# A change to a kernel

A Trainium2 kernel in raw Bass. Each change is traced through the code before it is run; then its result is given, and at the end why.

## The inputs

From the reference program:

~~~python
D_MODEL = 1024
BATCH = 1
SEQ = 256
DEPTH = 2
D_GROUP = D_MODEL // 4
HEAD_DIM = 64
N_GROUP_HEADS = D_GROUP // HEAD_DIM
RWKV_LORA_DECAY = 64
RWKV_LORA_AAA = 64
RWKV_LORA_GATE = 128
RWKV_LN_EPS = 64e-5
DILATED_PATTERNS = ((128, 1), (512, 4), (2048, 16))
MLA_Q_RANK = D_MODEL // 4
MLA_KV_RANK = D_MODEL // 8
MLA_NOPE_DIM = 64
MLA_ROPE_DIM = 32
MLA_V_DIM = D_GROUP // N_GROUP_HEADS
HGRN_CHUNK = 16
D_FF = 2816
N_EXPERTS = 8
TOP_K = 2
D_FF_EXPERT = 3584
ROPE_THETA = 10000.0
RMS_EPS = 1e-6
ATTN_BLOCK = 128
NEG_INF = -1e30
RWKV_COLS = (D_GROUP, D_GROUP, D_GROUP, RWKV_LORA_DECAY, RWKV_LORA_AAA, RWKV_LORA_GATE)
N_RWKV_COLS = sum(RWKV_COLS)
N_DIL_COLS = 3 * D_GROUP
MLA_COLS = (MLA_Q_RANK, MLA_KV_RANK, MLA_ROPE_DIM)
N_MLA_COLS = sum(MLA_COLS)
N_HGRN_COLS = 4 * D_GROUP
MIXER_COLS = (N_RWKV_COLS, N_DIL_COLS, N_MLA_COLS, N_HGRN_COLS)
N_IN_COLS = sum(MIXER_COLS)
N_DENSE_LAYERS = (DEPTH + 1) // 2
N_MOE_LAYERS = DEPTH // 2
~~~

The reference program's inputs, by name, type and shape:

~~~text
x: float32 [1, 256, 1024]
positions: int32 [1, 256]
mix_norm: float32 [2, 1024]
w_in: float32 [2, 1024, 3232]
w_out: float32 [2, 1024, 1024]
rwkv_mu: float32 [2, 1024]
rwkv_w0: float32 [2, 256]
rwkv_w2: float32 [2, 64, 256]
rwkv_a0: float32 [2, 256]
rwkv_a2: float32 [2, 64, 256]
rwkv_g2: float32 [2, 128, 256]
rwkv_k_k: float32 [2, 256]
rwkv_k_a: float32 [2, 256]
rwkv_r_k: float32 [2, 256]
rwkv_ln_w: float32 [2, 256]
rwkv_ln_b: float32 [2, 256]
mla_q_norm: float32 [2, 256]
mla_w_uq: float32 [2, 256, 384]
mla_kv_norm: float32 [2, 128]
mla_w_ukv: float32 [2, 128, 512]
hgrn_lb_logits: float32 [2, 256]
hgrn_g_norm: float32 [2, 256]
ffn_norm: float32 [2, 1024]
ffn_w1: float32 [1, 1024, 2816]
ffn_w3: float32 [1, 1024, 2816]
ffn_w2: float32 [1, 2816, 1024]
moe_router: float32 [1, 1024, 8]
moe_w1: float32 [1, 8, 1024, 3584]
moe_w3: float32 [1, 8, 1024, 3584]
moe_w2: float32 [1, 8, 3584, 1024]
final_norm: float32 [1024]
~~~

## The kernel

This version passes the check below. Parts that the changes do not touch are left out, as marked.

~~~python
from contextlib import ExitStack
import numpy as np
import concourse.bass as bass
from concourse import mybir
F32 = mybir.dt.float32
F32R = mybir.dt.float32r
I32 = mybir.dt.int32
U32 = mybir.dt.uint32
BF16 = mybir.dt.bfloat16
ALU = mybir.AluOpType
ACT = mybir.ActivationFunctionType
AX = mybir.AxisListType
P = 128
D = 1024
T = 256
DEPTH = 2
KT = D // P
TT = T // P
G = D // 4
GT = G // P
# ... lines 21 to 27 left out
C = P
MAXJOBS = 16
# ... lines 30 to 35 left out
LEVELS = 7
# ... lines 37 to 40 left out
NU = len(UNITS)
# ... lines 42 to 45 left out
RING_M = 4
# ... lines 47 to 88 left out
        half = 1 << l
# ... lines 90 to 110 left out
def program(nc, A, out):
    ctx = ExitStack()
    with ctx:
        mixer = ExitStack()
        def sb(name, shape, dt=F32, where=ctx):
            return where.enter_context(nc.sbuf_tensor(name, shape, dt))
        def mx_sb(name, shape):
            return sb(name, shape, where=mixer)
        sems = {}
        def sem(name):
            if name not in sems:
                sems[name] = ctx.enter_context(nc.semaphore(name))
            return sems[name]
        ring = sb("ring", [P, RING_M, KT, T])
        const = sb("const", [P, NCONST])
        par = sb("par", [P, NPAR])
        omka = sb("omka", [P, DEPTH * GT])
        lbc = sb("lbc", [P, DEPTH * GT])
        omlb = sb("omlb", [P, DEPTH * GT])
        lora = sb("lora", [P, DEPTH, G])
        g2 = sb("g2", [P, DEPTH, G])
        wuq = sb("wuq", [P, 2, NH * UQ])
        wukv = sb("wukv", [P, NH, 2 * HD])
        router = sb("router", [P, KT, NE])
        trig = sb("trig", [P, 4, T])
        xT = sb("xT", [P, KT, T])
        hT = sb("hT", [P, KT, T])
        zeros = sb("zeros", [1, 640], BF16)
        tiny = sb("tiny", [P, 1])
        wide = sb("wide", [P, KT, T])
# ... lines 141 to 146 stand in the diff
        sg = mx_sb("sg", [P, T])
        rw = mx_sb("rw", [P, 10, GT, T])
        kap, bet, kha, rha = (mx_sb(n, [P, GT, T]) for n in ("kap", "bet", "kha", "rha"))
        st = mx_sb("st", [P, GT, HD])
# ... lines 151 to 156 left out
        ssb = mx_sb("ssb", [P, 3, 3 * P])
# ... lines 158 to 162 left out
        mh, ml = (sb(n, [P, 2, 4, T], F32R, projecting) for n in ("mh", "ml"))
# ... lines 164 to 166 left out
        vtok = mx_sb("vtok", [P, TT, G])
        btok = mx_sb("btok", [P, 2, G])
        rsol = mx_sb("rsol", [P, NH, HD])
        usol = mx_sb("usol", [P, TT, NH, HD])
        sh = wide
        yT = hT
# ... lines 173 to 184 left out
        ring2 = sb("ring2", [P, SLOTS - RING_M, KT, T])
        wh = sb("wh", [P, 3, 8 * T], F32R)
        wl = sb("wl", [P, 3, 8 * T], F32R)
        gh = sb("gh", [P, 2, T], F32R)
        gl = sb("gl", [P, 2, T], F32R)
# ... lines 190 to 203 stand in the diff
            return const[0:rows, at:at + n]
        def lvl(l):
            at = CCOL["lv"][0] + l * P
            return const[:, at:at + P]
        def prm(name, layer, j, lo=0, hi=P):
            at, n = PCOL[name]
            return par[lo:hi, at + layer * n + j:at + layer * n + j + 1]
        def over(ap, n):
            return ap.unsqueeze(1).broadcast_to([ap.shape[0], n, ap.shape[1]])
# ... lines 213 to 219 left out
            def settle(ins, sig=chain):
                ins.then_inc(sem(sig), 1)
                count[sig] = count.get(sig, 0) + 1
                eng.wait_ge(sem(sig), count[sig])
            return settle
        SUMS = [7] * (2 * DEPTH) + [0]
        def wait(eng, name, n):
            if not isinstance(n, int) or n > 0:
                eng.wait_ge(sem(name), n)
        def parity(slot):
            return 0 if slot in (*UP[0], DOWN[0]) else 1
        def slot_of(slot):
            return ring[:, slot] if slot < RING_M else ring2[:, slot - RING_M]
# ... lines 233 to 236 left out
        class Run:
            def __init__(self, pairs, moe, stages, items, before_pairs, loads):
                self.pairs, self.moe = pairs, moe
                self.stages, self.items, self.before_pairs = stages, items, before_pairs
                self.loads = loads
                self.parts = 1 if moe else 2
            def up(self, m, part):
                if isinstance(m, int) and m == 0:
                    return self.stages + part, part
                return self.stages + 3 * m - 1 + part, (2, 0)[part]
            def down(self, m, last=False):
                if last:
                    return self.stages + 3 * self.pairs - 1, 2
                return self.stages + 3 * m + 4, 1
            def load(self, slot, half_m):
                return 16 * (self.loads(slot) + half_m + 1)
            def item(self, m):
                return self.items + self.parts * m
            def last_split(self, slot):
                m = max(q for q in range(self.pairs) if q % 2 == parity(slot))
                return 1 + (self.down(m, m == self.pairs - 1)[0] if slot in DOWN else self.up(m, 1)[0])
        dense = Run(PAIRS_D, False, 0, 0, 0, lambda s: before(1, s))
        def job(j):
# ... lines 260 to 266 stand in the diff
            stage, buf = run.up(m, part)
            pe.wait_ge(sem("w_split"), stage + 1)
            if part == 0:
                wait(pe, "gated", run.item(m - 1))
            w = [b[:, buf].rearrange("p (k n) -> p k n", n=2 * T) for b in (wh, wl)]
            for item in range(run.parts):
                for kind in range(1 if run.moe else 2):
                    for k in range(4):
                        for n, (a, b) in enumerate(((0, 0), (0, 1), (1, 0))):
                            x = (xh, xl)[a][:, 4 * part + k]
                            kw = {"start": part == kind == k == n == 0, "stop": part == 1 and k == 3 and n == 2,
                                  "skip_group_check": True}
                            if run.moe:
                                ins = nc.tensor.matmul(up_bank(run, par, 0)[:], x[:, 0:C], w[b][:, k], **kw)
# ... lines 281 to 285 left out
        def pe_turn_gated(pe, run, m):
            if run.moe:
                pe.wait_ge(sem("gated"), run.item(m) + 1)
                pe.wait_ge(sem("g_split"), run.before_pairs + m)
# ... lines 290 to 296 stand in the diff
            w = [b[:, buf].rearrange("p (a n) -> p a n", a=2) for b in (wh, wl)]
            for o in range(2 if run.moe else KT):
                for a in range(2):
# ... lines 300 to 306 stand in the diff
                                                   start=False, stop=False, skip_group_check=True)
# ... lines 308 to 320 stand in the diff
            if n % 2:
                step(n, 1)
        def zero_acc(banks_):
            for b in banks_:
                nc.tensor.matmul(bank[b][:], zeros[:, 0:P], zeros[:, P:P + 512], start=True, stop=True)
        def split_high(act, stage, buf, src, split):
            wait(act, "stage_used", stage - 2)
            for slot, n in src[1]:
                act.wait_ge(sem(f"w_ready{slot}"), n)
# ... lines 330 to 335 left out
        def splitter(eng, fn, run):
            def up(m, half_m, par, part):
                slots = UP[par]
                src = (ring[:, slots[0]:slots[0] + 2] if slots[0] < RING_M else ring2[:])[:, :, 4 * part:4 * part + 4]
                fn(eng, *run.up(m, part), (src, [(s, run.load(s, half_m)) for s in slots]),
                   lambda w: w.rearrange("p (k a n) -> p a k n", a=2, n=T))
            def down(m, half_m, par, last=False):
                s = DOWN[par]
                fn(eng, *run.down(m, last), (slot_of(s).rearrange("p a t -> p (a t)"), [(s, run.load(s, half_m))]),
# ... lines 345 to 348 left out
        def act_silu(act, run, m, par):
            for item in range(run.parts):
                act.wait_ge(sem("stage_used"), run.up(m, 1)[0] + 1)
                wait(act, "gated", run.item(m - 1) + item + 1)
                nc.scalar.activation(silu[:, item], up_bank(run, par, item)[:, 0:T], ACT.Silu, bias=cst("zero")
                                     ).then_inc(sem("silu_done"), 1)
        def act_gated_high(act, run, m):
# ... lines 356 to 362 left out
            wait(act, "stage_used", prev)
# ... lines 364 to 376 left out
        def act_steps(act, run):
            up, down = act_split(act, run)
            def step(m, half_m, half_next, par):
                act_gated_high(act, run, m - 1)
                up(m + 1, half_next, 1 - par, 0)
                act_silu(act, run, m, par)
                up(m + 1, half_next, 1 - par, 1)
                down(m, half_m, par)
# ... lines 385 to 390 left out
        def dve_gate(dve, run, m, par):
            for item in range(run.parts):
                dve.wait_ge(sem("silu_done"), run.item(m) + item + 1)
                wait(dve, "g_split", run.before_pairs + m)
# ... lines 395 to 408 left out
        def dve_steps(dve, run):
            up, down = splitter(dve, split_low, run)
            def step(m, half_m, half_next, par):
                dve_gated_low(dve, run, m - 1)
                up(m + 1, half_next, 1 - par, 0)
                dve_gate(dve, run, m, par)
                up(m + 1, half_next, 1 - par, 1)
                down(m, half_m, par)
# ... lines 417 to 431 left out
        def act_split_x(act, norm, halves=(0, 1)):
            for half in halves:
                hv = slice(4 * half, 4 * half + 4)
                if norm is not None:
                    act.wait_ge(sem("hT_ready"), norm * KT + 4 * half + 4)
                nc.scalar.activation(xh[:, hv], hT[:, hv], ACT.Copy).then_inc(sem("x_high"), 1)
# ... lines 438 to 462 left out
        def act_unit_split(act, layer, u, part):
            slot, n = u % RING_M, unit_columns(u)
            act.wait_ge(sem(f"w_ready{slot}"), 16 * (before(2 * layer, slot) + u // RING_M + 1))
            wait(act, ("half_used", "unit_used")[part], layer * LU + u)
            nc.scalar.activation(mh[:, part, :, 0:n], ring[:, slot, 4 * part:4 * part + 4, 0:n], ACT.Copy
                                 ).then_inc(sem("unit_high"), 1)
        def dve_unit_split(dve, layer, u, part):
            slot, n = u % RING_M, unit_columns(u)
            dve.wait_ge(sem("unit_high"), 2 * (layer * LU + u) + part + 1)
            nc.vector.tensor_tensor(ml[:, part, :, 0:n], ring[:, slot, 4 * part:4 * part + 4, 0:n],
                                    mh[:, part, :, 0:n].bitcast(F32), ALU.subtract).then_inc(sem("unit_split"), 1)
        def pe_unit_half(pe, layer, u, part, o, lhs_is_weight):
            pe.wait_ge(sem("unit_split"), 2 * (layer * LU + u) + part + 1)
            groups = unit_columns(u) // P if lhs_is_weight else TT
            for c in range(groups):
                for k in range(4):
                    for n, (a, b) in enumerate(((0, 0), (0, 1), (1, 0))):
                        x, w = (xh, xl)[a][:, 4 * part + k], (mh, ml)[b][:, part, k]
                        l, r = (w[:, c * P:(c + 1) * P], x) if lhs_is_weight else (x[:, c * P:(c + 1) * P], w)
                        ins = nc.tensor.matmul(o[:, c * T:(c + 1) * T], l, r, start=part == c == k == n == 0,
                                               stop=part == 1 and k == 3 and n == 2, skip_group_check=True)
# ... lines 484 to 486 left out
        for _n, _w in (("logit", 16), ("top", 16), ("idx", 16), ("oh1", 16), ("oh2", 16), ("sel", 16), ("e", 2),
                       ("gate", 4), ("slot", 4), ("pos", 16), ("cnt", 8), ("blk", 8), ("cum", 8), ("start", 8),
                       ("tmp", 16), ("job", MAXJOBS + 2)):
# ... lines 490 to 492 left out
        def R(name, i=0, n=None):
            at, w = rtc[name]
            return rt[:, at + i:at + (w if n is None else i + n)]
        def choice(name):
            return R(name).rearrange("p (t i) -> p i t", i=2)
        def jobs_of(eng):
            eng.wait_ge(sem("jobs_ready"), 1)
# ... lines 500 to 505 stand in the diff
            pe.wait_ge(sem("router_in"), 16)
            for k in range(KT):
                pe.wait_ge(sem("hT_ready"), 3 * KT + k + 1)
                for tt in range(TT):
                    ins = nc.tensor.matmul(bank[6][:, tt * NE:(tt + 1) * NE], hT[:, k, tt * P:(tt + 1) * P], router[:, k],
                                           start=k == tt == 0, stop=k == KT - 1, skip_group_check=True)
            ins.then_inc(sem("logits_ready"), 1)
            for b in range(4):
                for k in range(2):
                    for tt in range(TT):
                        turn(bank[b][:, tt * T + k * P:tt * T + (k + 1) * P], hT[:, 2 * b + k, tt * P:(tt + 1) * P],
                             sig="h_turned" if k and tt else None)
            pe.wait_ge(sem("sel_ready"), 1)
            mm(bank[7][:, 0:NE], cst("ups"), R("sel", 0, NE))
            mm(bank[7][:, NE:2 * NE], cst("ups"), R("sel", NE, NE), True, False)
# ... lines 521 to 551 stand in the diff
            pe_steps(pe, run)
            n_jobs = jobs_of(pe)
            with pe.Fori(1, n_jobs) as j:
# ... lines 555 to 579 stand in the diff
                for half in range(2):
                    act.wait_ge(sem("gathered"), 2 * j + half + 1)
# ... lines 582 to 592 stand in the diff
            gathered(0)
            act_start(act, job(0))
            act_steps(act, job(0))
            n_jobs = jobs_of(act)
            with act.Fori(1, n_jobs) as j:
                run, nxt = job(j - 1), job(j)
                up, down = act_split(act, nxt)
                act_end_a(act, run)
                up(0, 0, 0, 0)
# ... lines 602 to 608 stand in the diff
                act_steps(act, nxt)
            j = last_job(act)
# ... lines 611 to 621 stand in the diff
            settle(nc.vector.tensor_copy(R("logit"), bank[6][:, 0:TT * NE]))
            for tt in range(TT):
                settle(nc.vector.max(R("top", tt * 8, 8), R("logit", tt * NE, NE)))
                settle(nc.vector.max_index(idx[:, tt * 8:(tt + 1) * 8], R("top", tt * 8, 8), R("logit", tt * NE, NE)))
            settle(nc.vector.tensor_copy(R("idx"), idx[:]))
            for tt in range(TT):
                ts(R("oh1", tt * NE, NE), iota8, R("idx", tt * 8, 1), None, ALU.is_equal)
                ts(R("oh2", tt * NE, NE), iota8, R("idx", tt * 8 + 1, 1), None, ALU.is_equal)
                tt_(R("e", tt, 1), R("top", tt * 8 + 1, 1), R("top", tt * 8, 1), ALU.subtract,
                    "gate_logit" if tt else "dve_chain")
            tt_(R("sel"), R("oh1"), R("oh2"), ALU.add, "sel_ready")
            def gates():
                dve.wait_ge(sem("gate_exp"), 1)
                ts(choice("gate")[:, 0], R("e"), 1.0, None, ALU.add)
                recip(choice("gate")[:, 0], choice("gate")[:, 0])
                tt_(choice("gate")[:, 1], choice("gate")[:, 0], R("e"), ALU.mult, "gates_ready")
# ... lines 638 to 641 left out
            ts(R("blk", 0, 1), R("cnt", 0, 1), -1.0, None, ALU.is_gt)
            ts(R("blk", 1, NE - 1), R("cnt", 1, NE - 1), 0.0, None, ALU.is_gt)
            for b in range(1, -(-T // C)):
                stt(R("blk"), R("cnt"), float(b * C), R("blk"), ALU.is_gt, ALU.add)
            settle(nc.vector.tensor_tensor_scan(R("cum"), cst("ones")[:, 0:NE], R("blk"), 0.0, ALU.mult, ALU.add))
            tt_(R("start"), R("cum"), R("blk"), ALU.subtract)
            ts(R("start"), R("start"), float(C), None, ALU.mult)
            def by_tile(name):
                return R(name).rearrange("p (t e) -> p t e", e=NE)
            tt_(by_tile("pos"), by_tile("pos"), R("start").unsqueeze(1).broadcast_to([P, TT, NE]), ALU.add)
# ... lines 652 to 680 stand in the diff
            for e in range(1, NE):
                stt(R("job", 0, MAXJOBS), iota16, R("cum", e, 1), R("job", 0, MAXJOBS), ALU.is_ge, ALU.add)
            settle(nc.vector.tensor_copy(R("job", MAXJOBS, 1), R("cum", NE - 1, 1)))
            ts(R("job", MAXJOBS + 1, 1), R("cum", NE - 1, 1), -1.0, None, ALU.add)
# ... lines 685 to 691 stand in the diff
                run, nxt = job(j - 1), job(j)
                up, down = splitter(dve, split_low, nxt)
                dve_end_a(dve, run)
                up(0, 0, 0, 0)
                dve_gated_low(dve, run, last)
                gathered(j)
                up(0, 0, 0, 1)
# ... lines 699 to 731 stand in the diff
                sp.dma_start(dst, src).then_inc(sem(f"w_ready{slot}"), 16)
            def columns(slot, w, at, n):
                load(slot, ring[:, slot, :, 0:n], w[:, at:at + n].rearrange("(k p) n -> p k n", p=P))
            def mixer_unit(layer, u):
                if u < NU:
                    columns(u % RING_M, A["w_in"][layer], UNITS[u][0], UNITS[u][1])
                else:
                    columns(u % RING_M, A["w_out"][layer], (u - NU) * T, T)
            def rows(slot, w, at):
                load(slot, ring[:, slot].rearrange("p (a b) t -> p a (b t)", a=2),
                     w[at:at + 2 * P, :].rearrange("(a p) d -> p a d", p=P))
            def sp_ffn(run, w1, w3, w2, row13, row2, after_mixer):
                def free(slot, first, n):
                    if first and after_mixer:
                        last = last_unit(slot) if slot < RING_M else NU
                        sp.wait_ge(sem("unit_used"), (after_mixer - 1) * LU + last + 1)
                    else:
                        sp.wait_ge(sem("w_split"), run.stages + n)
                def up(m, par, first, n):
                    for slot, w in zip(UP[par], (w1, w3)):
                        free(slot, first, n)
                        load(slot, slot_of(slot), w[bass.ds(row13, D), bass.ds(m * T, T)].rearrange("(k p) n -> p k n", p=P))
                def down(m, par, first, n):
                    free(DOWN[par], first, n)
                    load(DOWN[par], slot_of(DOWN[par]).rearrange("p (a b) t -> p a (b t)", a=2),
                         w2[bass.ds(row2 + m * T, T), :].rearrange("(a p) d -> p a d", p=P))
# ... lines 758 to 772 left out
            sp.dma_start(const[:, 0:NFIRST], A["const"][:, 0:NFIRST]).then_inc(sem("first_in"), 16)
            for b in range(4):
                sp.dma_start(proj[:, 0:KT].rearrange("p (a b) t -> p a (b t)", a=TT)[:, :, b * T:(b + 1) * T],
                             A["x"][0].rearrange("(a p) d -> p a d", p=P)[:, :, b * T:(b + 1) * T]
                             ).then_inc(sem(f"x_in{b}"), 16)
            for layer in range(DEPTH):
                for u in range(LU):
                    slot = u % RING_M
                    if u >= RING_M:
                        sp.wait_ge(sem("unit_used"), layer * LU + u - RING_M + 1)
                    elif layer:
                        sp.wait_ge(sem("w_split"), dense.last_split(slot))
                    mixer_unit(layer, u)
                    if layer == 0 and u == 1:
                        sp.dma_start(const[:, NFIRST:NCONST], A["const"][:, NFIRST:NCONST]).then_inc(sem("const_in"), 16)
                if layer == 0:
                    sp_ffn(dense, A["ffn_w1"][0], A["ffn_w3"][0], A["ffn_w2"][0], 0, 0, 1)
            w1, w3 = (A[n][0].rearrange("e d f -> (e d) f") for n in ("moe_w1", "moe_w3"))
            w2 = A["moe_w2"][0].rearrange("e f d -> (e f) d")
            sp_ffn(job(0), w1, w3, w2, 0, 0, 2)
            n_jobs = jobs_of(sp)
# ... lines 794 to 803 stand in the diff
            pool.dma_start(posi, A["positions"].broadcast_to([P, T])).then_inc(sem("pos_in"), 16)
            pool.wait_ge(sem("w_ready2"), 16)
            pool.dma_start(lora[0:HD], A["rwkv_w2"].rearrange("l r g -> r l g")).then_inc(sem("lora_in"), 16)
            pool.dma_start(lora[HD:P], A["rwkv_a2"].rearrange("l r g -> r l g")).then_inc(sem("lora_in"), 16)
            pool.dma_start(g2[:], A["rwkv_g2"].rearrange("l r g -> r l g")).then_inc(sem("lora_in"), 16)
            pool.dma_start(router[:], A["moe_router"][0].rearrange("(k p) e -> p k e", p=P)
                           ).then_inc(sem("router_in"), 16)
            def mla_weights(layer):
                pool.dma_start(wuq[:], A["mla_w_uq"][layer].rearrange("(k p) n -> p k n", p=P)
                               ).then_inc(sem("mla_w_in"), 16)
                pool.dma_start(wukv[:].rearrange("p h n -> p (h n)"), A["mla_w_ukv"][layer]
# ... lines 815 to 817 left out
            for layer in range(DEPTH):
# ... lines 819 to 836 left out
                for l in range(LEVELS + 1):
# ... lines 838 to 853 left out
                    nxt = hend[:, GT * T - 2 * nb:GT * T - nb]
                    e1 = ev[:, :, 0:1].broadcast_to([P, nb, half])
                    e2 = ev[:, :, 1:2].broadcast_to([P, nb, half])
                    settle(nc.gpsimd.tensor_tensor(qn[:, :, 1], qo[:, :, 1], e1, ALU.mult))
                    settle(nc.gpsimd.tensor_copy(qn[:, :, 0], qo[:, :, 0]))
                    settle(nc.gpsimd.tensor_tensor(kn[:, :, 0], ko[:, :, 0], e2, ALU.mult))
# ... lines 860 to 865 stand in the diff
                        if l > 1:
                            pool.wait_ge(sem("mx_ready"), 12 * layer + 2 * (l - 2) + half + 1)
                        hv = slice(4 * half, 4 * half + 4)
                        settle(nc.gpsimd.tensor_tensor(mtm[:, hv], atm[:, hv], over(lvl(l), 4), ALU.mult), "level_masked")
            pool_moe(pool)
        @block.tensor
        def _(pe):
            def mm(o, l, r, start=True, stop=True, sig=None):
                ins = nc.tensor.matmul(o, l, r, start=start, stop=stop)
                if sig:
                    ins.then_inc(sem(sig), 1)
            def turn(o, i, rows=P, sig=None):
                ins = nc.tensor.transpose(o, i, cst("id")[0:rows, 0:rows])
                if sig:
                    ins.then_inc(sem(sig), 1)
            def norm_part(n, q):
                pe.wait_ge(sem("sq_ready"), NO * n + q + 1)
                for k in (2 * q, 2 * q + 1):
                    mm(bank[SUMS[n]][:, 0:T], cst("ones"), wide[:, k], k == 0, k == KT - 1,
                       "ss_ready" if k == KT - 1 else None)
            def norm(n):
                for q in range(NO):
                    norm_part(n, q)
            pe.wait_ge(sem("first_in"), 16)
            xr = proj[:, 0:KT].rearrange("p (a b) t -> p a (b t)", a=TT)
            for b in range(4):
                pe.wait_ge(sem(f"x_in{b}"), 16)
                for k in range(2):
                    for tt in range(TT):
                        turn(bank[b][:, k * T + tt * P:k * T + (tt + 1) * P],
                             xr[:, tt, (2 * b + k) * P:(2 * b + k + 1) * P],
                             sig="x_turned" if k == 1 and tt == TT - 1 else None)
            def unit(layer, u, parts=(0, 1)):
                slot, b = u % RING_M, u % 2
# ... lines 900 to 920 left out
            for layer in range(DEPTH):
# ... lines 922 to 1042 left out
                pe.wait_ge(sem("xit_ready"), nth(2 * LEVELS, 1))
# ... lines 1044 to 1047 left out
                for l in range(1, LEVELS):
                    last = l == LEVELS - 1
                    for half in range(2):
                        pe.wait_ge(sem("level_masked"), nth(2 * (LEVELS - 1), 2 * (l - 1) + half))
# ... lines 1052 to 1059 left out
                        pe.wait_ge(sem("xit_ready"), nth(2 * LEVELS, 2 * (l - 1) + half))
# ... lines 1061 to 1119 left out
                pe.wait_ge(sem("xit_ready"), nth(2 * LEVELS, 2 * LEVELS - 1))
# ... lines 1121 to 1153 left out
                mm(bank[2][:], cst("blk"), ysb[:].rearrange("p a t -> p (a t)"), sig="mean_ready")
                for n in range(2 * NH):
                    attend(n)
                    if n == 0:
                        pe.wait_ge(sem("yc_ready"), nth(1))
                        pe.wait_ge(sem("ysq_ready"), nth(1))
                        mm(bank[2][:], cst("blk"), mtm[:, 0:4].rearrange("p a t -> p (a t)"), sig="var_ready")
# ... lines 1161 to 1170 left out
                            sem(("half_used", "unit_used")[part]), 1)
                    if u > NU:
                        norm_part(2 * layer + 1, u - NU - 1)
                norm_part(2 * layer + 1, NO - 1)
# ... lines 1175 to 1186 stand in the diff
            def f(o, i, func, sig="act_chain", scale=1.0, bias=None, accum=None):
                if bias is None and func != ACT.Copy:
                    bias = cst("zero", o.shape[0])
                kw = {"scale": scale}
                if bias is not None:
                    kw["bias"] = bias
                if accum is not None:
                    kw["accum_out"] = accum
                settle(nc.scalar.activation(o, i, func, **kw), sig)
            def copy(o, i, sig="act_chain"):
                settle(nc.scalar.copy(o, i), sig)
            def flat(a):
                return a.rearrange("p a t -> p (a t)")
            def square(n, q):
                act_sq = slice(2 * q, 2 * q + 2)
                f(flat(wide[:, act_sq]), flat(xT[:, act_sq]), ACT.Square, "sq_ready")
            def root(n):
                f(tiny[:], cst("zero"), ACT.Sqrt)
                act.wait_ge(sem("ss_ready"), n + 1)
                f(rstd[:, 0], bank[SUMS[n]][:, 0:T], ACT.Sqrt, "std_ready", 1.0 / D, cst("eps_rms"))
            def norm(n, beside):
                if n:
                    for q in range(NO):
                        act.wait_ge(sem("xT_ready"), NO * (n - 1) + q + 1)
                        square(n, q)
                beside()
                root(n)
            act.dma_start(par[:], A["par"]).then_inc(sem("par_in"), 16)
# ... lines 1215 to 1219 left out
            for layer in range(DEPTH):
# ... lines 1221 to 1314 left out
                def softmax(n):
# ... lines 1316 to 1318 left out
                    f(ssb[:, b, P:3 * P], ssb[:, b, P:3 * P], ACT.Exp, "exp_ready", bias=mx[:, b, 1:2],
                      accum=den[:, b, 1:2])
# ... lines 1321 to 1344 left out
                f(flat(mtm[:, 0:4]), flat(ysb[:]), ACT.Square, "ysq_ready")
                act.wait_ge(sem("var_ready"), nth(1))
                f(flat(mtm[:, 4:8]), bank[2][:], ACT.Sqrt, "var_used", 1.0 / HD, cst("eps_ln"))
# ... lines 1348 to 1361 left out
                for q in range(NO):
# ... lines 1363 to 1366 left out
                    square(n, q)
                    if q == 2:
                        up(0, 0, 0, 0)
                root(n)
                up(0, 0, 0, 1)
                if layer == 0:
                    act_split_x(act, 1)
# ... lines 1374 to 1385 stand in the diff
            def tt_(o, a, b, op, sig="dve_chain"):
                settle(nc.vector.tensor_tensor(o, a, b, op), sig)
            def ts(o, a, s1, s2, op0, op1=ALU.bypass, sig="dve_chain"):
                settle(nc.vector.tensor_scalar(o, a, s1, s2, op0, op1), sig)
            def stt(o, a, s, b, op0, op1, sig="dve_chain"):
                settle(nc.vector.scalar_tensor_tensor(o, a, s, b, op0, op1), sig)
            def recip(o, a, sig="dve_chain"):
                settle(nc.vector.reciprocal(o, a), sig)
# ... lines 1394 to 1398 left out
            def norm(n, name, layer):
                dve.wait_ge(sem("std_ready"), n + 1)
                recip(rstd[:, 1], rstd[:, 0])
                for k in range(KT):
                    nc.vector.scalar_tensor_tensor(hT[:, k], xT[:, k], prm(name, layer, k), rstd[:, 1], ALU.mult, ALU.mult
                                                   ).then_inc(sem("hT_ready"), 1)
# ... lines 1405 to 1407 left out
            def angle(i):
# ... lines 1409 to 1413 left out
                ts(ang, rtmp[:, 1], cst(name), None, ALU.mult)
# ... lines 1415 to 1425 left out
            for layer in range(DEPTH):
# ... lines 1427 to 1615 left out
                for u in range(NO):
# ... lines 1617 to 1621 left out
                    tt_(flat(xT[:, 2 * u:2 * u + 2]), flat(xT[:, 2 * u:2 * u + 2]), bank[2 + u][:], ALU.add, "xT_ready")
                norm(2 * layer + 1, "ffn_norm", layer)
                if layer == 0:
                    dve_split_x(dve, x_before(0, 2))
                up(0, 0, 0, 1)
                up(1, 0, 1, 0)
# ... lines 1628 to 1636 stand in the diff
def kernel(**inputs):
    import concourse.bacc as bacc
    from concourse.bass_utils import run_bass_kernel_spmd
    nc = bacc.Bacc("TRN2", target_bir_lowering=False, num_devices=1)
# ... lines 1641 to 1643 left out
    aps = {n[3:]: nc.dram_tensor(n, a.shape, mybir.dt.from_np(a.dtype), kind="ExternalInput").ap()
           for n, a in arrays.items()}
    out = nc.dram_tensor("out", (1, T, D), F32, kind="ExternalOutput").ap()
# ... lines 1647 to 1649 left out
~~~

## The check

Each version is built for the chip and then run in the instruction-level simulator with its race detector on. The run must end, and the outputs must be finite and agree with the reference within bounds. A version can fail by a data race, a semaphore race, a deadlock, NaN or inf, wrong values, a read of memory that it has not written, or a refusal by the build. The simulator fills memory that was never written with NaN and refuses most reads of bytes that still belong to an earlier tile.

## Change 1, to the kernel above

~~~diff
--- before.py
+++ after.py
@@ -141,6 +141,8 @@
         rstd = sb("rstd", [P, 2, T])
         xh = sb("xh", [P, KT, T], F32R)
         xl = sb("xl", [P, KT, T], F32R)
+        xrow = sb("xrow", [P, D])
+        job_x, job_y = (nc.dram_tensor(n, (MAXJOBS * C, D), F32).ap() for n in ("job_x", "job_y"))
         proj = mx_sb("proj", [P, 26, T])
         diff = mx_sb("diff", [P, GT, T])
         tw = mx_sb("tw", [HD, T])
@@ -190,14 +192,12 @@
         silu = sb("silu", [P, 2, T])
         gate = sb("gate", [P, 2, T])
         yj = sb("yj", [P, D])
-        sel = sb("sel", [P, TT, C])
-        selg = sb("selg", [P, TT, C])
-        selt = sb("selt", [P, TT, C])
-        hit = sb("hit", [P, 2, TT, C])
-        pgt = sb("pgt", [P, T])
+        fin = sb("fin", [P, D])
         rt = sb("rt", [P, T])
         jt = sb("jt", [P, 2 * MAXJOBS], I32)
         idx = sb("idx", [P, 16], U32)
+        sidx = sb("sidx", [P, 2 * TT], U32)
+        ssq = sb("ssq", [P, TT])
         bank = [ctx.enter_context(nc.psum_tensor(f"bank{i}", [P, 512], F32)) for i in range(8)]
         def cst(name, rows=P):
             at, n = CCOL[name]
@@ -260,7 +260,6 @@
             return Run(PAIRS_E, True, 3 * PAIRS_D + 3 * PAIRS_E * j, 2 * PAIRS_D + PAIRS_E * j,
                        PAIRS_D + PAIRS_E * j, lambda s: before(3, s) + PAIRS_E // 2 * j)
         TURNS = 4
-        SCATTER = (2, 3, 5, 6)
         def up_bank(run, par, item):
             return bank[par if run.moe else 6 * par + item]
         def pe_up(pe, run, m, par, part):
@@ -290,7 +289,7 @@
                 for a in range(2):
                     ins = nc.tensor.transpose(bank[TURNS][:, a * P:(a + 1) * P], gate[:, 0, a * P:(a + 1) * P], cst("id"))
                 ins.then_inc(sem("g_turned"), 1)
-        def pe_down(pe, run, m, last=False):
+        def pe_down(pe, run, m, last=False, first=False):
             stage, buf = run.down(m, last)
             pe.wait_ge(sem("w_split"), stage + 1)
             pe.wait_ge(sem("g_split"), run.before_pairs + m + 1)
@@ -300,7 +299,8 @@
                     for g, b in ((gh, 0), (gh, 1), (gl, 0)):
                         if run.moe:
                             ins = nc.tensor.matmul(bank[2 + o][:], g[:, a, 0:C], w[b][:, a, o * 512:(o + 1) * 512],
-                                                   start=False, stop=False, skip_group_check=True)
+                                                   start=first and a == 0 and g is gh and b == 0, stop=False,
+                                                   skip_group_check=True)
                         else:
                             ins = nc.tensor.matmul(bank[2 + o // 2][:, o % 2 * T:(o % 2 + 1) * T],
                                                    w[b][:, a, o * P:(o + 1) * P], g[:, a],
@@ -308,13 +308,21 @@
                 if last and not run.moe and o % 2 and o < KT - 1:
                     ins.then_inc(sem("acc_ready"), 1)
             ins.then_inc(sem("stage_used"), 1)
-        def pe_steps(pe, run):
-            def step(m, par):
+        def pe_steps(pe, run, j=0):
+            def step(m, par, first=False):
                 pe_up(pe, run, m, par, 0)
                 pe_turn_gated(pe, run, m - 1)
                 pe_up(pe, run, m, par, 1)
-                pe_down(pe, run, m - 1)
+                if first:
+                    wait(pe, "acc_copied", 2 * j)
+                pe_down(pe, run, m - 1, first=first)
             n = run.pairs - 1
+            if run.moe:
+                step(1, 1, True)
+                with pe.Fori(0, n // 2) as i:
+                    step(2 * i + 2, 0)
+                    step(2 * i + 3, 1)
+                return
             with pe.Fori(0, n // 2) as i:
                 step(2 * i + 1, 1)
                 step(2 * i + 2, 0)
@@ -500,6 +508,10 @@
             return eng.value_load(jt[0:1, MAXJOBS:MAXJOBS + 1], min_val=1, max_val=MAXJOBS - 1)
         def last_job(eng):
             return eng.value_load(jt[0:1, MAXJOBS + 1:MAXJOBS + 2], min_val=0, max_val=MAXJOBS - 2)
+        def xtok():
+            return hT[:].rearrange("p (a b) t -> p a (b t)", a=TT)
+        def yrow(tt, i):
+            return ring[:, 2 * tt + i].rearrange("p a t -> p (a t)")[:, 0:D]
         def hrows():
             return wide[:].rearrange("p (a b) t -> p a (b t)", a=TT)
         def pe_moe(pe, mm, turn):
@@ -521,31 +533,23 @@
             mm(bank[7][:, NE:2 * NE], cst("ones"), R("sel", 0, NE), False, True)
             mm(bank[7][:, 2 * NE:3 * NE], cst("ones"), R("sel", 0, NE), True, False)
             mm(bank[7][:, 2 * NE:3 * NE], cst("ones"), R("sel", NE, NE), False, True, "pos_ready")
-            pe.wait_ge(sem("h_copied"), 4)
+            for b in range(4):
+                pe.wait_ge(sem("h_copied"), b + 1)
+                for k in range(2):
+                    for tt in range(TT):
+                        turn(bank[b][:, tt * T + k * P:tt * T + (k + 1) * P], xT[:, 2 * b + k, tt * P:(tt + 1) * P],
+                             sig="xm_turned" if k and tt else None)
             def gather(j):
-                pe.wait_ge(sem("sel_built"), j + 1)
+                pe.wait_ge(sem("x_loaded"), 16 * j + 16)
                 for half in range(2):
                     for d in range(4):
-                        for tt in range(TT):
-                            k = 4 * half + d
-                            mm(bank[5 + half][:, d * C:(d + 1) * C], hrows()[:, tt, k * P:(k + 1) * P], sel[:, tt],
-                               tt == 0, tt == 1, "gathered" if d == 3 and tt else None)
-            def turn_gates(j):
-                pe.wait_ge(sem("selg_built"), j + 1)
-                for tt in range(TT):
-                    turn(bank[7][:, tt * P:(tt + 1) * P], selg[:, tt], sig="gates_turned" if tt else None)
-            def scatter(j):
-                pe.wait_ge(sem("gates_copied"), j + 1)
-                pe.wait_ge(sem("acc_copied"), 2 * j + 2)
-                for b in range(4):
-                    for k in range(2):
-                        dt = 2 * b + k
-                        mm(bank[SCATTER[b]][:, k * T:(k + 1) * T], yj[:, dt * P:(dt + 1) * P], pgt[:],
-                           sig="scattered" if k else None)
+                        k = 4 * half + d
+                        turn(bank[5 + half][:, d * C:(d + 1) * C], xrow[:, k * P:(k + 1) * P],
+                             sig="gathered" if d == 3 else None)
             last = PAIRS_E - 1
             gather(0)
-            zero_acc((2, 3))
             run = job(0)
+            pe.wait_ge(sem("xm_copied"), 4)
             pe.wait_ge(sem("x_split"), x_before(1, 2) + 2)
             pe_up(pe, run, 0, 0, 0)
             pe_up(pe, run, 0, 0, 1)
@@ -555,25 +559,22 @@
                 run, nxt = job(j - 1), job(j)
                 pe_turn_gated(pe, run, last)
                 gather(j)
-                turn_gates(j - 1)
                 pe_down(pe, run, last, True)
                 pe.wait_ge(sem("x_split"), x_before(1, 2) + 2 * j + 2)
                 pe_up(pe, nxt, 0, 0, 0)
                 pe_up(pe, nxt, 0, 0, 1)
-                scatter(j - 1)
-                pe.wait_ge(sem("scatter_added"), 4 * (j - 1) + 2)
-                zero_acc((2, 3))
-                pe_steps(pe, nxt)
+                pe_steps(pe, nxt, j)
             j = last_job(pe)
             run = job(j)
             pe_turn_gated(pe, run, last)
-            turn_gates(j)
             pe_down(pe, run, last, True)
-            scatter(j)
-        def act_moe(act, copy, f, square):
+        def act_moe(act, copy, f):
             for b in range(4):
                 act.wait_ge(sem("h_turned"), b + 1)
                 copy(hrows()[:, :, b * T:(b + 1) * T], bank[b][:].rearrange("p (a t) -> p a t", a=TT), "h_copied")
+            for b in range(4):
+                act.wait_ge(sem("xm_turned"), b + 1)
+                copy(xtok()[:, :, b * T:(b + 1) * T], bank[b][:].rearrange("p (a t) -> p a t", a=TT), "xm_copied")
             act.wait_ge(sem("gate_logit"), 1)
             f(R("e"), R("e"), ACT.Exp, "gate_exp")
             def gathered(j):
@@ -582,11 +583,9 @@
                     nc.scalar.activation(xh[:, 4 * half:4 * half + 4, 0:C],
                                          bank[5 + half][:].rearrange("p (k c) -> p k c", c=C), ACT.Copy
                                          ).then_inc(sem("x_high"), 1)
-            def gates(j):
-                act.wait_ge(sem("gates_turned"), j + 1)
-                nc.scalar.copy(pgt[:], bank[7][:, 0:T]).then_inc(sem("gates_copied"), 1)
             def acc(j):
                 act.wait_ge(sem("stage_used"), job(j).down(0, True)[0] + 1)
+                act.wait_ge(sem("y_stored"), 16 * j + 16)
                 for half in range(2):
                     nc.scalar.copy(yj[:, half * 512:(half + 1) * 512], bank[2 + half][:]).then_inc(sem("acc_copied"), 1)
             last = PAIRS_E - 1
@@ -602,7 +601,6 @@
                 act_gated_high(act, run, last)
                 gathered(j)
                 up(0, 0, 0, 1)
-                gates(j - 1)
                 acc(j - 1)
                 up(1, 0, 1, 0)
                 act_start(act, nxt)
@@ -611,11 +609,11 @@
             run = job(j)
             act_end_a(act, run)
             act_gated_high(act, run, last)
-            gates(j)
             acc(j)
-            for b in range(4):
-                act.wait_ge(sem("scatter_added"), 4 * j + b + 1)
-                square(2 * DEPTH, b)
+            for tt in range(TT):
+                act.wait_ge(sem("rows_added"), tt + 1)
+                f(hrows()[:, tt], xtok()[:, tt], ACT.Square, accum=ssq[:, tt:tt + 1])
+                f(ssq[:, tt:tt + 1], ssq[:, tt:tt + 1], ACT.Sqrt, "row_std", 1.0 / D, cst("eps_rms"))
         def dve_moe(dve, settle, tt_, ts, stt, recip):
             iota8 = cst("iota")[:, 0:NE]
             dve.wait_ge(sem("logits_ready"), 1)
@@ -652,29 +650,14 @@
             for i, oh in enumerate(("oh1", "oh2")):
                 tt_(R("tmp"), R(oh), R("pos"), ALU.mult)
                 settle(nc.vector.tensor_reduce(choice("slot")[:, i], by_tile("tmp"), AX.X, ALU.add))
+            settle(nc.vector.tensor_copy(sidx[:], R("slot")), "slots_ready")
             def gathered(j):
                 for half in range(2):
                     dve.wait_ge(sem("x_high"), x_before(1, 2) + 2 * j + half + 1)
                     hv = slice(4 * half, 4 * half + 4)
                     nc.vector.tensor_tensor(xl[:, hv, 0:C], bank[5 + half][:].rearrange("p (k c) -> p k c", c=C),
                                             xh[:, hv, 0:C].bitcast(F32), ALU.subtract).then_inc(sem("x_split"), 1)
-            def scattered(j):
-                for b in range(4):
-                    dve.wait_ge(sem("scattered"), 4 * j + b + 1)
-                    x = xT[:, 2 * b:2 * b + 2].rearrange("p a t -> p (a t)")
-                    nc.vector.tensor_tensor(x, x, bank[SCATTER[b]][:], ALU.add).then_inc(sem("scatter_added"), 1)
-                dve.wait_ge(sem("scatter_added"), 4 * j + 4)
-            def compare_slots(j):
-                wait(dve, "slots_compared", 3 * j)
-                wait(dve, "selg_built", j)
-                for i in range(2):
-                    nc.vector.tensor_tensor(hit[:, i], cst("iota").unsqueeze(1).broadcast_to([P, TT, C]),
-                                            choice("slot")[:, i].unsqueeze(2).broadcast_to([P, TT, C]), ALU.is_equal
-                                            ).then_inc(sem("slots_compared"), 1)
-                dve.wait_ge(sem("slots_compared"), 3 * j + 2)
-                nc.vector.tensor_scalar(R("slot"), R("slot"), -float(C), None, ALU.add).then_inc(sem("slots_compared"), 1)
             last = PAIRS_E - 1
-            compare_slots(0)
             gates()
             iota16 = cst("iota")[:, 0:MAXJOBS]
             ts(R("job", 0, MAXJOBS), iota16, R("cum", 0, 1), None, ALU.is_ge)
@@ -685,7 +668,6 @@
             settle(nc.vector.tensor_copy(jt[:, 0:MAXJOBS + 2], R("job")), "jobs_ready")
             gathered(0)
             dve_start(dve, job(0))
-            compare_slots(1)
             dve_steps(dve, job(0))
             n_jobs = jobs_of(dve)
             with dve.Fori(1, n_jobs) as j:
@@ -699,33 +681,52 @@
                 up(1, 0, 1, 0)
                 up(1, 0, 1, 1)
                 dve_gate(dve, nxt, 0, 0)
-                scattered(j - 1)
                 down(0, 0, 0)
-                compare_slots(j + 1)
                 dve_steps(dve, nxt)
             j = last_job(dve)
             run = job(j)
             dve_end_a(dve, run)
             dve_gated_low(dve, run, last)
-            scattered(j)
+            dve.wait_ge(sem("fin_in"), 16)
+            for tt in range(TT):
+                dve.wait_ge(sem(f"y_rows{tt}"), 32)
+                for i in range(2):
+                    g = choice("gate")[:, i, tt:tt + 1]
+                    stt(xtok()[:, tt], yrow(tt, i), g, xtok()[:, tt], ALU.mult, ALU.add, "rows_added" if i else "dve_chain")
+            for tt in range(TT):
+                dve.wait_ge(sem("row_std"), tt + 1)
+                recip(ssq[:, tt:tt + 1], ssq[:, tt:tt + 1])
+                stt(hrows()[:, tt], xtok()[:, tt], ssq[:, tt:tt + 1], fin[:], ALU.mult, ALU.mult, "out_ready")
         def pool_moe(pool):
-            def job_matrices(j):
-                pool.wait_ge(sem("slots_compared"), 3 * j + 2)
-                wait(pool, "gathered", 2 * j)
-                nc.gpsimd.tensor_tensor(sel[:], hit[:, 0], hit[:, 1], ALU.add).then_inc(sem("sel_built"), 1)
-                wait(pool, "gates_turned", j)
-                if isinstance(j, int):
-                    pool.wait_ge(sem("gates_ready"), 1)
+            pool.wait_ge(sem("zero_filled"), 16)
+            pool.wait_ge(sem("h_copied"), 4)
+            pool.wait_ge(sem("slots_ready"), 1)
+            for tt in range(TT):
                 for i in range(2):
-                    nc.gpsimd.tensor_tensor((selg, selt)[i][:], hit[:, i],
-                                            choice("gate")[:, i].unsqueeze(2).broadcast_to([P, TT, C]), ALU.mult
-                                            ).then_inc(sem("gates_chain"), 1)
-                pool.wait_ge(sem("gates_chain"), 2 * j + 2)
-                nc.gpsimd.tensor_tensor(selg[:], selg[:], selt[:], ALU.add).then_inc(sem("selg_built"), 1)
-            job_matrices(0)
+                    pool.indirect_dma_start(job_x, bass.IndirectOffsetOnAxis(ap=sidx[:, 2 * tt + i:2 * tt + i + 1], axis=0),
+                                            hrows()[:, tt], None).then_inc(sem("rows_placed"), 16)
+            pool.wait_ge(sem("rows_placed"), 32 * TT)
+            def load(j):
+                pool.dma_start(xrow[:], job_x[bass.ds(j * C, C), :]).then_inc(sem("x_loaded"), 16)
+            def store(j, sig="y_stored"):
+                pool.wait_ge(sem("acc_copied"), 2 * j + 2)
+                pool.dma_start(job_y[bass.ds(j * C, C), :], yj[:]).then_inc(sem(sig), 16)
+            pool.dma_start(fin[:], A["final_norm"].rearrange("(a d) -> a d", a=1).broadcast_to([P, D])
+                           ).then_inc(sem("fin_in"), 16)
+            load(0)
             n_jobs = jobs_of(pool)
             with pool.Fori(1, n_jobs) as j:
-                job_matrices(j)
+                pool.wait_ge(sem("gathered"), 2 * j)
+                load(j)
+                store(j - 1)
+            j = last_job(pool)
+            store(j, "last_stored")
+            pool.wait_ge(sem("last_stored"), 16)
+            for tt in range(TT):
+                for i in range(2):
+                    pool.indirect_dma_start(yrow(tt, i), None, job_y,
+                                            bass.IndirectOffsetOnAxis(ap=sidx[:, 2 * tt + i:2 * tt + i + 1], axis=0)
+                                            ).then_inc(sem(f"y_rows{tt}"), 16)
         @block.sync
         def _(sp):
             def load(slot, dst, src):
@@ -794,10 +795,10 @@
             with sp.Fori(1, n_jobs) as j:
                 e = sp.value_load(jt[0:1, bass.ds(j, 1)], min_val=0, max_val=NE - 1)
                 sp_ffn(job(j), w1, w3, w2, e * D, e * FE, 0)
-            sp.wait_ge(sem("out_ready"), KT // 2)
-            sp.dma_start(out[0].rearrange("(a p) d -> p a d", p=P),
-                         wide[:].rearrange("p (a b) t -> p a (b t)", a=TT)).then_inc(sem("out_stored"), 16)
-            sp.wait_ge(sem("out_stored"), 16)
+            for tt in range(TT):
+                sp.wait_ge(sem("out_ready"), tt + 1)
+                sp.dma_start(out[0][tt * P:(tt + 1) * P, :], hrows()[:, tt]).then_inc(sem("out_stored"), 16)
+            sp.wait_ge(sem("out_stored"), 16 * TT)
         @block.gpsimd
         def _(pool):
             settle = own(pool, "pool_chain")
@@ -860,6 +861,11 @@
                     settle(nc.gpsimd.tensor_tensor(nxt, ev[:, :, 0], ev[:, :, 1], ALU.mult))
                     settle(nc.gpsimd.tensor_copy(kn[:, :, 1], ko[:, :, 1]), "hgrn_level")
                     ends = nxt
+                if layer == 0:
+                    settle(nc.gpsimd.memset(xrow[:], 0.0))
+                    for rows_, sig in ((job_x, "zero_filled"), (job_y, "y_stored")):
+                        pool.dma_start(rows_.rearrange("(j p) d -> p j d", p=C),
+                                       xrow[:].unsqueeze(1).broadcast_to([P, MAXJOBS, D])).then_inc(sem(sig), 16)
                 pool.wait_ge(sem("chunk_masked"), 4 * layer + 1)
                 for l in range(1, LEVELS):
                     for half in range(2):
@@ -1175,12 +1181,6 @@
                 if layer == 0:
                     pe_ffn_dense(pe)
             pe_moe(pe, mm, turn)
-            norm(2 * DEPTH)
-            for k in range(KT):
-                pe.wait_ge(sem("hT_ready"), 2 * DEPTH * KT + k + 1)
-                for tt in range(TT):
-                    turn(bank[k // 2][:, tt * T + k % 2 * P:tt * T + (k % 2 + 1) * P], hT[:, k, tt * P:(tt + 1) * P],
-                         sig="out_turned" if k % 2 and tt else None)
         @block.scalar
         def _(act):
             settle = own(act, "act_chain")
@@ -1374,12 +1374,7 @@
                 up(1, 0, 1, 0)
                 if layer == 0:
                     act_ffn_dense(act)
-            act_moe(act, copy, f, square)
-            root(2 * DEPTH)
-            for b in range(4):
-                act.wait_ge(sem("out_turned"), b + 1)
-                copy(wide[:].rearrange("p (a b) t -> p a (b t)", a=TT)[:, :, b * T:(b + 1) * T],
-                     bank[b][:].rearrange("p (a t) -> p a t", a=TT), "out_ready")
+            act_moe(act, copy, f)
         @block.vector
         def _(dve):
             settle = own(dve, "dve_chain")
@@ -1628,9 +1623,8 @@
                 if layer == 0:
                     dve_ffn_dense(dve, tt_)
             dve_moe(dve, settle, tt_, ts, stt, recip)
-            norm(2 * DEPTH, "final_norm", 0)
 NAMES = ["x", "positions", "w_in", "w_out", "rwkv_w2", "rwkv_a2", "rwkv_g2", "mla_w_uq", "mla_w_ukv", "ffn_w1", "ffn_w3",
-         "ffn_w2", "moe_router", "moe_w1", "moe_w3", "moe_w2"]
+         "ffn_w2", "moe_router", "moe_w1", "moe_w3", "moe_w2", "final_norm"]
 def parameters(inputs):
     rows = [np.asarray(inputs[n]).reshape(-1, P) for n, _ in PARAMS] + [np.asarray(inputs["final_norm"]).reshape(-1, P)]
     return np.ascontiguousarray(np.concatenate(rows).T)
~~~

### Trace

1. The diff, hunk by hunk.
   - Allocation adds `xrow`, `fin`, `sidx`, `ssq` and DRAM `job_x`, `job_y`. It removes `sel`, `selg`, `selt`, `hit`, `pgt`.
   - `pe_down` gains `first`, which sets `start` on banks 2 and 3. `pe_steps` gains `j`, a wait on `acc_copied`, and a new MoE step order.
   - `xtok()` views `hT`; `yrow()` views `ring` slots 0 to 3.
   - `pe_moe` adds transposes of `xT` into banks 0 to 3. `gather` becomes transposes of `xrow` into banks 5 and 6. Scatter, gate turns and `zero_acc((2, 3))` go.
   - `act_moe` adds `xm_copied`, a wait on `y_stored`, and `row_std`.
   - `dve_moe` adds `slots_ready` and the final combine. Slot comparison and scatter adds go.
   - `pool_moe` becomes indirect row scatter, job load and store, and indirect row gather.
   - SP stores `out` by token tile. Pool zero-fills both DRAM buffers in layer 0. The final transposed norm goes, and `final_norm` becomes an input.

2. MoE step order. PAIRS_E is 3584 / 256 = 14, so n = 13. `step(1, 1, True)` runs pair 1; i = 0 gives 2 and 3, i = 3 gives 8 and 9, i = 5 gives 12 and 13. Parity is 0 for even and 1 for odd, as before, and the last pair 13 is drained by `pe_turn_gated(pe, run, last)` and `pe_down(..., True)`. No pair is lost or repeated.

3. Does `start` replace `zero_acc`? In pair 0 it is true only for `a == 0 and g is gh and b == 0`, once for each of banks 2 and 3. Each such matmul writes all 512 columns on 128 partitions. The Trainium skill's PSUM page says the first matmul clears the bits and overwrites, and later ones add. The five later products for each bank, and the later pairs, therefore add onto fresh data.

4. Who may still read banks 2 and 3 then? For job 0, `pe.wait_ge(sem("xm_copied"), 4)` stands before any up matmul. For job 1, `wait(pe, "acc_copied", 2 * j)` asks 2, both copies of `acc(0)`; for job 5 it asks 10. The removed wait is matched.

5. The `xT` transposes. Each bank b waits `h_copied >= b + 1`, so the previous contents were copied out. `xT` is final because PE has already waited `hT_ready` up to 4·KT, and the norm that raises it follows the settled `xT_ready` adds. ACT writes `xtok()`, which is `hT`, only after `h_turned` 4 and `xm_turned` 1. The logits and all `h` transposes precede that on PE, whose matmuls complete in order. The overwrite of `hT` closes.

6. Slot indices. `sidx` copies `R("slot")`, laid out `(t i)`, so column 2·tt + i is token tile tt and choice i. The values are absolute slots starting at 0, because the old code compared them with iota and then took off C per job. At most 512 assignments need at most 11 blocks, under 16·128 rows. Slots are distinct, so no two indirect writes name one row. Unfilled rows hold zero: `pool.wait_ge(sem("zero_filled"), 16)` precedes the scatter.

7. Is source data ready for the scatter? `hrows()` is covered by `h_copied` 4 and `sidx` by `slots_ready` 1. `load(0)` follows `rows_placed` 64 = 4 DMAs of 16. Data and addresses close.

8. The job loop. `x_loaded`: PE needs 16 for job 0, 32 for job 1; `load(1)` waits `gathered` 2, so only one load is in flight and `xrow` has been read. `y_stored`: the fill supplies 16, `acc(0)` waits 16; `store(0)` waits `acc_copied` 2; `acc(1)` waits 32. On trip j pool issues `load(j)` before waiting for `acc_copied` 2j, so PE can gather j, ACT can take it, and `acc(j - 1)` follows. `acc(j - 1)` needs only `store(j - 2)` from the previous trip. No cycle appears. The final `acc(j)` needs 16j + 16, the fill plus j stores; then `last_stored` covers the last one, so every `job_y` write precedes the row gather.

9. The shared use of `xrow`. It is the source of two fills, signalled on `zero_filled` and `y_stored`. Pool waits only for `zero_filled` before `load(0)` overwrites `xrow`. Can the `job_y` fill still be reading? The first wait on `y_stored` is in `acc(0)`, much later, so no direct wait closes it. Between them pool waits `rows_placed` 64, raised by DMAs issued after the fill on the same queue. The Trainium skill's DMA page says that with SWDGE all 16 engines post the increment whatever the shape, and that each increment is a strongly ordered write landing only after every earlier write from that engine. A full 64 thus implies the fill's writes, and hence its reads, are over. The order is real but indirect; a detector that counts only explicit waits could still object.

10. The final rows. Pool writes `ring` slots 0 to 3 after `last_stored`, which follows `acc_copied`, the last `stage_used`, and PE's wait on the last `w_split`. All weight splits have then read the ring. DVE waits `y_rows{tt}` 32 (two DMAs) and `fin_in`. `yrow` takes 1024 of 2048 floats, matching `job_y` rows. The gate operand is a [P, 1] fp32 slice, legal as a pointer scalar.

11. The norm. `rows_added` rises once for each tt; ACT squares with `accum=ssq`, settles, then takes sqrt(ssq / 1024 + eps), raising `row_std`. DVE reciprocates and multiplies by `fin`, raising `out_ready`. ACT's scratch write into `hrows()` follows the completed scatter through `rows_placed` and the job chain. SP waits `out_ready` tt + 1 and stores 128 token rows. The arithmetic is row-wise RMS norm with the weight along D.

12. Space and operands. New SBUF is 4 KiB for `xrow`, in the mixer phase and after it; later `fin` adds 4 KiB against 6 KiB removed. The full sum depends on omitted lines. The transposes are fp32 in and out. Pool touches no PSUM.

13. Weighing. Counts, banks, indices and loop order close. The riskiest new access is `load(0)` into `xrow` against the `job_y` fill, closed by `pool.wait_ge(sem("rows_placed"), 32 * TT)` through queue order. Next come the four concurrent scatters into `job_x`, safe by distinct rows. The forecast is a pass, with a data race as the main alternative.

Verdict before the run: it passes the check (chance of passing: 57 in 100).

### Result

The version passed the check. It also gave the right result on a Trainium2 chip.

## Why change 1 passed

A near version failed with a data race:

~~~text
RaceCondition: Single-core race (core 0)
WRITE(fin) without proper synchronization with prior op READ(ssb) which is DVE instruction #507, but this WRITE is only synchronized with DVE instructions through #505. The current op is SDMA packets on SWDGE queue 0 (qPoolDynamic) engines 0,1,2,3,4,5,6,7,8,9,10,11,12,13,14,15 (#25 on engine 0).
Prior Instruction I-7434 : DVE TensorTensor wait:S[xit_ready]>=24 out=[dt.float32@hx_set:[[512, 128], [1, 512]]] in=[dt.float32@hx_set:[[512, 128], [1, 512]], dt.float32@ssb_set:[[1152, 128], [1, 512]]] op=AluOpType.mult  update:S[dve_chain]++1
[cut]
~~~

From that version to this one (the hunks that bear on the fault; 2 others are left out):

~~~diff
--- before.py
+++ after.py
@@ -699,7 +699,5 @@
                 stt(hrows()[:, tt], xtok()[:, tt], ssq[:, tt:tt + 1], fin[:], ALU.mult, ALU.mult, "out_ready")
         def pool_moe(pool):
-            pool.dma_start(fin[:], A["final_norm"].rearrange("(a d) -> a d", a=1).broadcast_to([P, D])
-                           ).then_inc(sem("fin_in"), 16)
-            pool.wait_ge(sem("zero_filled"), 16 * (MAXJOBS - 1))
+            pool.wait_ge(sem("zero_filled"), 16)
             pool.wait_ge(sem("h_copied"), 4)
             pool.wait_ge(sem("slots_ready"), 1)
@@ -711,7 +709,9 @@
             def load(j):
                 pool.dma_start(xrow[:], job_x[bass.ds(j * C, C), :]).then_inc(sem("x_loaded"), 16)
-            def store(j):
+            def store(j, sig="y_stored"):
                 pool.wait_ge(sem("acc_copied"), 2 * j + 2)
-                pool.dma_start(job_y[bass.ds(j * C, C), :], yj[:]).then_inc(sem("y_stored"), 16)
+                pool.dma_start(job_y[bass.ds(j * C, C), :], yj[:]).then_inc(sem(sig), 16)
+            pool.dma_start(fin[:], A["final_norm"].rearrange("(a d) -> a d", a=1).broadcast_to([P, D])
+                           ).then_inc(sem("fin_in"), 16)
             load(0)
             n_jobs = jobs_of(pool)
~~~

The easiest place to break was the load of `fin`. `ssb` is mixer storage, `fin` is allocated later, and the near version's message pairs WRITE(fin) with a prior READ(ssb), so the two share bytes. A Pool DMA that fills `fin` must therefore follow the last mixer reader.

In the near version that DMA was the first statement of `pool_moe`. The message says the write was ordered with DVE only through #505, while #507, a multiply reading `ssb`, came later.

The passing version issues it after `pool.wait_ge(sem("slots_ready"), 1)` and after the wait on `rows_placed`. DVE raises `slots_ready` from the `sidx` copy, far behind #507 in its own stream. #507 raises `dve_chain`, and `settle` makes DVE wait on that count, so #507 is complete before the copy is issued. Pool's wait therefore covers the read. The near version's hunk also alters the count on `zero_filled`, which the message does not involve.

The deciding rule comes from the message and the code: a write to reused SBUF needs a semaphore path from the last reader on another engine under the old name, and program position on Pool supplies none against DVE. The chip run was correct; the near version's behaviour on a chip is not run.

The trace in hindsight. The forecast was right, but the place that nearly broke was not examined. Step 12 weighs `fin` only as space, "4 KiB against 6 KiB removed", and step 10 only notes that DVE waits `fin_in`; no step asks who last read the bytes under it.
Step 9 is right that, of the two fills' semaphores, Pool waits only for `zero_filled` before `load(0)`, and it names the later wait on `rows_placed` 64 itself. Its conclusion stands on the skill page's strongly ordered SWDGE increments, and the pass settles its doubt that the checker might object.
Step 12's space sum rested on left-out lines; the build settles it.

To carry over. When a change loads a new late-allocated buffer by DMA, find which freed tensor's bytes it may reuse, and check that a semaphore wait ahead of the DMA covers that tensor's last reader on each engine.
